# A change to a kernel

A Trainium2 kernel in Tile. Each change is traced through the code before it is run; then its result is given, and at the end why.

## The inputs

From the reference program:

~~~python
D_MODEL = 2048
BATCH = 1
SEQ = 256
DEPTH = 1
GLA_HEADS = 4
GLA_DK = 128
GLA_DV = 256
GLA_GATE_RANK = 16
GLA_GATE_NORM = 16.0
GLA_CHUNK = 64
SWA_Q_HEADS = 16
SWA_KV_HEADS = 4
SWA_GROUP = SWA_Q_HEADS // SWA_KV_HEADS
SWA_HEAD_DIM = 64
SWA_WINDOW = 128
SWA_BLOCK = 128
N_GROUPS = 4
EXPERTS_PER_GROUP = 16
N_EXPERTS = N_GROUPS * EXPERTS_PER_GROUP
EXPERT_TOP_K = 2
D_EXPERT = 256
RMS_EPS = 1e-6
GLA_QK_W = GLA_HEADS * GLA_DK
GLA_V_W = GLA_HEADS * GLA_DV
SWA_Q_W = SWA_Q_HEADS * SWA_HEAD_DIM
SWA_KV_W = SWA_KV_HEADS * SWA_HEAD_DIM
MIX_WIDTH = GLA_V_W + SWA_Q_W
IN_SPLITS = (GLA_QK_W, GLA_QK_W, GLA_V_W, GLA_V_W, GLA_GATE_RANK, SWA_Q_W, SWA_KV_W, SWA_KV_W)
IN_WIDTH = GLA_QK_W * 2 + GLA_V_W * 2 + GLA_GATE_RANK + SWA_Q_W + SWA_KV_W * 2
kernel_name = "hymba_gla_swa_sink_alibi_hmoe"
_drawn_inputs = setup_inputs
def setup_inputs(seed: int = 0) -> dict:
    key = jax.random.key(seed)
    ks = jax.random.split(key, 20)
    L, D = DEPTH, D_MODEL
    nrm = lambda k, shape, scale: jax.random.normal(k, shape, jnp.float32) * scale
    return {
        "x": nrm(ks[0], (BATCH, SEQ, D), 1.0),
        "norm_mix_g": 1.0 + nrm(ks[1], (L, D), 0.02),
        "w_in": nrm(ks[2], (L, D, IN_WIDTH), D ** -0.5),
        "w_gk_up": nrm(ks[3], (L, GLA_GATE_RANK, GLA_QK_W), GLA_GATE_RANK ** -0.5),
        "b_gk": nrm(ks[4], (L, GLA_QK_W), 0.1) + 2.0,
        "gla_norm_g": 1.0 + nrm(ks[5], (L, GLA_HEADS, GLA_DV), 0.02),
        "swa_sinks": nrm(ks[6], (L, SWA_Q_HEADS), 0.5),
        "w_out": nrm(ks[7], (L, MIX_WIDTH, D), MIX_WIDTH ** -0.5),
        "norm_ffn_g": 1.0 + nrm(ks[8], (L, D), 0.02),
        "w_group": nrm(ks[9], (L, D, N_GROUPS), D ** -0.5),
        "b_group": nrm(ks[10], (L, N_GROUPS), 0.01),
        "w_router": nrm(ks[11], (L, D, N_EXPERTS), D ** -0.5),
        "b_router": nrm(ks[12], (L, N_EXPERTS), 0.01),
        "w_gate": nrm(ks[13], (L, N_EXPERTS, D, D_EXPERT), D ** -0.5),
        "w_up": nrm(ks[14], (L, N_EXPERTS, D, D_EXPERT), D ** -0.5),
        "w_down": nrm(ks[15], (L, N_EXPERTS, D_EXPERT, D), D_EXPERT ** -0.5),
        "norm_final_g": 1.0 + nrm(ks[16], (D,), 0.02),
    }
def setup_inputs(seed=0):
    import zlib
    import numpy as np
    out = dict(_drawn_inputs(seed))
    spreads = {}
    factors = {'b_group': 8.0,
     'b_router': 10.019,
     'norm_final_g': 24.478,
     'gla_norm_g': 3.119,
     'swa_sinks': 3.733}
    for name, (base, spread) in spreads.items():
        noise = np.random.default_rng([zlib.crc32(name.encode()), seed]).standard_normal(out[name].shape)
        drawn = base * np.exp(spread * noise) if base else spread * noise
        out[name] = __import__('jax').numpy.asarray(drawn.astype(out[name].dtype))
    for name, factor in factors.items():
        out[name] = (out[name] * factor).astype(out[name].dtype)
    return out
~~~

## The kernel

This version passes the check below.

~~~python
from contextlib import ExitStack
import concourse.bass as bass
import concourse.tile as tile
from concourse import mybir
from concourse.masks import make_identity
from concourse._compat import with_exitstack
F32 = mybir.dt.float32
F32R = mybir.dt.float32r
BF16 = mybir.dt.bfloat16
U32 = mybir.dt.uint32
I32 = mybir.dt.int32
AF = mybir.ActivationFunctionType
OP = mybir.AluOpType
AX = mybir.AxisListType
PSUM = bass.MemoryType.PSUM
P = 128
T = 256
NT = T // P
D = 2048
KT = D // P
EPS = 1e-6
GH, GDK, GDV, GR, GC = 4, 128, 256, 16, 64
GATE_NORM = 16.0
SH, SKV, SHD, SW = 16, 4, 64, 128
NG, EPG, NE, DE = 4, 16, 64, 256
SLOTS = 32
EB = P // SLOTS
IW = 4624
NEG = -1.0e30
C_GQ, C_GK, C_GV, C_GR, C_GLR, C_SQ, C_SK, C_SV = 0, 512, 1024, 2048, 3072, 3088, 4112, 4368
_DBG = None
_MK = None
def mk(l):
    if _MK:
        _MK(l)
def dbg(tc, name, ap):
    if _DBG is not None:
        _DBG(tc, name, ap)
@with_exitstack
def hymba_kernel(ctx: ExitStack, tc, x, norm_mix_g, w_in, w_gk, gla_norm_g, swa_sinks, w_out, norm_ffn_g, ffn_g_route, w_route,
                 b_route, w_gate, w_up, w_down, norm_final_g, out):
    nc = tc.nc
    V, A, G, TE, SP = nc.vector, nc.scalar, nc.gpsimd, nc.tensor, nc.sync
    out = out[0]
    cst = ctx.enter_context(tc.tile_pool(name="cst", bufs=1))
    sm = ctx.enter_context(tc.tile_pool(name="sm", bufs=2))
    ps = ctx.enter_context(tc.tile_pool(name="ps", bufs=4, space=PSUM))
    def pool(name, side="left"):
        p = tc.tile_pool(name=name, bufs=1, side=side, reuse_waits="tile")
        return p, p.__enter__()
    def close(p):
        p[0].__exit__(None, None, None)
    NW1, NW2, NW3, NS, NT2 = 4, 2, 2, 3, 10
    W = {0: pool("w1")}
    pl_t2 = pool("t2")
    pl_pj = pool("pj")
    pl_acc = pool("acc", "right")
    pl_sp = pool("sp", "right")
    pl_xt = pool("xt", "right")
    def t2(shape, name, dt=F32):
        return pl_t2[1].tile(shape, dt, name=name, tag="t", bufs=NT2)
    def tg(shape, name, dt=F32):
        return pl_pj[1].tile(shape, dt, name=name, tag="g", bufs=6)
    def pacc(name, shape=(P, 512)):
        return ps.tile(list(shape), F32, name=name, tag="acc", bufs=4)
    def ptmp(name, shape=(P, 512)):
        return ps.tile(list(shape), F32, name=name, tag="tmp", bufs=4)
    def row(ap, n):
        return bass.AP(tensor=ap.tensor, offset=ap.offset, ap=[[0, P], [1, n]])
    ms = W[0][1].tile([P, 2, 8, T], F32R, name="ms", tag="w", bufs=NW1)
    G.memset(ms[:, 0, 0, 0:2].bitcast(F32), 0.0)
    msh, msl = ms[:, 0], ms[:, 1]
    acc = pl_acc[1].tile([P, NT, D], F32, name="acc")
    gmT = cst.tile([P, KT], F32, name="gmT")
    A.dma_start(gmT, norm_mix_g)
    def load_x(h):
        for t in range(NT):
            s = slice(h * (D // 2), (h + 1) * (D // 2))
            SP.dma_start(acc[:, t, s], x[t * P:(t + 1) * P, s])
    ident = cst.tile([P, P], F32, name="ident")
    make_identity(nc, ident)
    def raw(shape, name, ring=0):
        return W[ring][1].tile(shape, F32, name=name, tag="w", bufs=(NW1, NW2, NW3)[ring])
    def load_w(src, c0, n, k0, name):
        w = raw([P, 8, n], name)
        SP.dma_start(w, src[k0 * P:(k0 + 8) * P, c0:c0 + n].rearrange("(k p) c -> p k c", p=P))
        return w
    def split(w, k0, n, name):
        hl = pl_sp[1].tile([P, 2, 2, n], F32R, name=name, tag="s", bufs=NS)
        A.activation(hl[:, 0], w[:, k0:k0 + 2, :], AF.Copy)
        V.tensor_sub(hl[:, 1], w[:, k0:k0 + 2, :], hl[:, 0].bitcast(F32))
        return hl
    def passes(pt, ah, al, wh, wl, first, last):
        for i, (a, w) in enumerate(((ah, wh), (ah, wl), (al, wh))):
            TE.matmul(pt, a, w, start=first and i == 0, stop=last and i == 2)
    def product(pt, ah, al, src, c0, n, k0, first, last, name, w=None):
        if w is None:
            w = load_w(src, c0, n, k0, name)
        for q in range(4):
            hl = split(w, 2 * q, n, f"{name}s{q}")
            for t in range(NT):
                for k in range(2):
                    kk = 2 * q + k
                    s = slice(t * P, (t + 1) * P)
                    passes(pt[t], ah[:, kk, s], al[:, kk, s], hl[:, 0, k, :], hl[:, 1, k, :],
                           first and kk == 0, last and kk == 7)
    mk("xT")
    load_x(0)
    w0 = [load_w(w_in, C_GLR, 272, 0, "wig_0")]
    load_x(1)
    w0.append(load_w(w_in, C_GLR, 272, 8, "wig_1"))
    xh = pl_xt[1].tile([P, KT, T], F32R, name="xh")
    xl = pl_xt[1].tile([P, KT, T], F32R, name="xl")
    for k in range(KT):
        p = ptmp(f"pxt{k}")
        for t in range(NT):
            TE.transpose(p[:, t * P:(t + 1) * P], acc[:, t, k * P:(k + 1) * P], ident)
        A.activation(xh[:, k, :], p[:, :T], AF.Copy, scale=gmT[:, k:k + 1])
        V.scalar_tensor_tensor(xl[:, k, :], p[:, :T], gmT[:, k:k + 1], xh[:, k, :].bitcast(F32),
                               op0=OP.mult, op1=OP.subtract)
    mk("consts")
    mhalf = cst.tile([P, 8], F32, name="mhalf")
    V.memset(mhalf, -0.5)
    def rsqrt_mean(dst, ss, n, width):
        tmp = sm.tile([P, 2], F32, name="rs_tmp")
        V.tensor_scalar(tmp[:, :width], ss, 1.0 / n, EPS, op0=OP.mult, op1=OP.add)
        G.tensor_tensor(dst, tmp[:, :width], mhalf[:, :width], op=OP.pow)
    def squares(dst, src, name):
        j = t2([P, 512], name)
        A.activation(j, src, AF.Square, accum_out=dst)
    pj = pl_pj[1]
    m12 = pj.tile([P, 2 * P], F32, name="m12")
    m3 = pj.tile([P, P], F32, name="m3")
    aT = pj.tile([P, P], F32, name="aT")
    g16 = 1.0 / GATE_NORM
    G.memset(m12, 0.0)
    G.memset(m3, 0.0)
    G.memset(aT, 0.0)
    for c in range(2):
        s = slice(c * GC, (c + 1) * GC)
        G.memset(m12[s, P + c * GC:P + (c + 1) * GC], g16)
        G.affine_select(m12[s, P + c * GC:P + (c + 1) * GC], m12[s, P + c * GC:P + (c + 1) * GC],
                        pattern=[[1, GC]], compare_op=OP.is_ge, fill=0.0, base=0, channel_multiplier=-1)
        G.memset(m3[s, s], g16)
        G.affine_select(m3[s, s], m3[s, s], pattern=[[-1, GC]], compare_op=OP.is_gt, fill=0.0, base=0,
                        channel_multiplier=1)
        G.memset(aT[s, s], 1.0)
        G.affine_select(aT[s, s], aT[s, s], pattern=[[1, GC]], compare_op=OP.is_ge, fill=0.0, base=0,
                        channel_multiplier=-1)
        lo = slice(c * GC, c * GC + GC // 2)
        hi = slice(c * GC + GC // 2, (c + 1) * GC)
        V.tensor_scalar(m12[lo, s], m12[lo, P + c * GC:P + (c + 1) * GC], -g16, None, op0=OP.add)
        V.tensor_copy(m12[hi, s], m12[hi, P + c * GC:P + (c + 1) * GC])
    own = pj.tile([P, P], F32, name="own")
    G.memset(own, 1.0)
    G.affine_select(own, own, pattern=[[-1, P]], compare_op=OP.is_ge, fill=0.0, base=0, channel_multiplier=1)
    rel = pj.tile([P, P], F32, name="rel")
    G.iota(rel, pattern=[[-1, P]], base=P, channel_multiplier=1, allow_small_or_imprecise_dtypes=True)
    V.scalar_tensor_tensor(rel, own, -float(P), rel, op0=OP.mult, op1=OP.add)
    sinks = pj.tile([P, SH], F32, name="sinks")
    G.dma_start(sinks, row(swa_sinks, SH))
    gng = pj.tile([P, GH * GDV], F32, name="gng")
    G.dma_start(gng, row(gla_norm_g, GH * GDV))
    wgk = pj.tile([GR + 1, GH * GDK], F32, name="wgk")
    G.dma_start(wgk, w_gk)
    chunks = {"g": (C_GLR, 272), "s1": (C_SQ + 256, 512), "s2": (C_SQ + 768, 512), "sv": (C_SV, 256),
              "gk": (C_GK, 512), "gq": (C_GQ, 512), "r0": (C_GR, 512), "r1": (C_GR + 512, 512),
              "v0": (C_GV, 512), "v1": (C_GV + 512, 512)}
    gqk = pj.tile([P, NT, 1024], F32, name="gqk")
    gr = pj.tile([P, NT, 1024], F32, name="gr")
    sq = pj.tile([P, NT, 1024], F32, name="sq", tag="sqv", bufs=1)
    glr = pj.tile([P, NT, GR], F32, name="glr")
    glrT = pj.tile([GR + 1, T], F32, name="glrT")
    V.memset(glrT, 1.0)
    skd, sv = {}, {}
    def project(c):
        c0, n = chunks[c]
        pt = [pacc(f"pj{c}_{t}", (P, n)) for t in range(NT)]
        for half in range(2):
            product(pt, xh[:, 8 * half:8 * half + 8], xl[:, 8 * half:8 * half + 8], w_in, c0, n, 8 * half,
                    half == 0, half == 1, f"wi{c}_{half}", w0[half] if c == "g" else None)
        return pt
    def scaled(dst, src, t, r=None):
        A.activation(dst, src, AF.Copy, scale=(rx if r is None else r)[:, t:t + 1])
    def evac(c, pt):
        for t in range(NT):
            p = pt[t]
            if c == "g":
                scaled(glr[:, t, :], p[:, :GR], t)
                scaled(sq[:, t, 0:256], p[:, GR:GR + 256], t, rxs)
            elif c == "gk":
                scaled(gqk[:, t, 512:1024], p, t)
            elif c == "gq":
                scaled(gqk[:, t, 0:512], p, t, rxg)
            elif c in ("v0", "v1"):
                j = int(c[1])
                scaled(gv[:, t, j * 512:(j + 1) * 512], p, t)
            elif c in ("r0", "r1"):
                j = int(c[1])
                s = slice(j * 512, (j + 1) * 512)
                A.activation(gr[:, t, s], p, AF.Silu, scale=rx[:, t:t + 1])
                V.tensor_mul(gr[:, t, s], gr[:, t, s], gng[:, s])
            elif c == "s1":
                scaled(sq[:, t, 256:768], p, t, rxs)
            elif c == "s2":
                scaled(sq[:, t, 768:1024], p[:, 0:256], t, rxs)
                skd[t] = t2([P, SKV, 2, SHD], "skd")
                for j in range(2):
                    scaled(skd[t][:, :, j, :], p[:, 256:512].rearrange("p (k d) -> p k d", d=SHD), t)
            else:
                sv[t] = pj.tile([P, SKV * SHD], F32, name=f"sv{t}")
                scaled(sv[t], p, t)
    KD, QE, AT = {}, {}, {}
    dec = pj.tile([P, GH, 4], F32, name="dec")
    def gla_rates():
        p = ptmp("pglr")
        for t in range(NT):
            TE.transpose(p[:GR, t * P:(t + 1) * P], glr[:, t, :], ident)
        V.tensor_copy(glrT[:GR, :], p[:GR, :T])
    def gla_keys(t):
        z = ptmp(f"pz{t}")
        TE.matmul(z, glrT[:, t * P:(t + 1) * P], wgk, start=True, stop=True)
        na = t2([P, 512], "na")
        V.tensor_scalar(na, z, -1.0, None, op0=OP.mult)
        V.tensor_tensor(na, z, na, op=OP.min)
        A.activation(na, na, AF.Exp)
        A.activation(na, na, AF.Ln, bias=1.0)
        la = t2([P, 512], "la")
        V.scalar_tensor_tensor(la, z, 0.0, na, op0=OP.min, op1=OP.subtract)
        E = {}
        KI = t2([P, GH, P], "ki")
        for hp in range(2):
            E[hp] = t2([P, 2, 2, P], "e12")
            p = ptmp(f"pb{t}{hp}")
            for j in range(2):
                h = 2 * hp + j
                TE.matmul(p[:, j * 256:(j + 1) * 256], la[:, h * P:(h + 1) * P], m12, start=True, stop=True)
            p4 = p.rearrange("p (j v i) -> p j v i", j=2, v=2)
            A.activation(E[hp], p4, AF.Exp)
            A.activation(KI[:, 2 * hp:2 * hp + 2], p4[:, :, 0, :], AF.Exp, scale=-1.0)
            V.tensor_copy(dec[:, 2 * hp:2 * hp + 2, 2 * t:2 * t + 2], E[hp][:, :, 1, GC - 1::GC])
        p = ptmp(f"pd{t}")
        TE.matmul(p, m3, la, start=True, stop=True)
        KD[t] = tg([P, 512], "kd")
        A.activation(KD[t], p, AF.Exp)
        V.tensor_mul(KD[t], KD[t], gqk[:, t, 512:1024])
        p = ptmp(f"pk{t}")
        for h in range(GH):
            TE.transpose(p[:, h * P:(h + 1) * P], gqk[:, t, 512 + h * P:512 + (h + 1) * P], ident)
        V.tensor_mul(KI, p.rearrange("p (h i) -> p h i", h=GH), KI)
        p = ptmp(f"pq{t}")
        for h in range(GH):
            TE.transpose(p[:, h * P:(h + 1) * P], gqk[:, t, h * P:(h + 1) * P], ident)
        p4 = p.rearrange("p (h i) -> p h i", h=GH)
        QI = t2([P, GH, P], "qi")
        QE[t] = tg([P, GH, P], "qe")
        for hp in range(2):
            s = slice(2 * hp, 2 * hp + 2)
            V.tensor_mul(QI[:, s], p4[:, s], E[hp][:, :, 0, :])
            V.tensor_mul(QE[t][:, s], p4[:, s], E[hp][:, :, 1, :])
        p = ptmp(f"pa{t}")
        for h in range(GH):
            TE.matmul(p[:, h * P:(h + 1) * P], KI[:, h, :], QI[:, h, :], start=True, stop=True)
        AT[t] = tg([P, GH, P], "at")
        G.memset(AT[t], 0.0)
        V.copy_predicated(AT[t], aT.bitcast(U32)[:, None, :].to_broadcast([P, GH, P]),
                          p.rearrange("p (h i) -> p h i", h=GH))
    def gla_out(hp):
        S = {}
        def state(c):
            t, s = c // 2, slice((c % 2) * GC, (c % 2 + 1) * GC)
            S[c + 1] = t2([P, 2, GDV], f"S{c + 1}")
            p = ptmp(f"pkv{c}{hp}")
            for j in range(2):
                h = 2 * hp + j
                TE.matmul(p[:, j * GDV:(j + 1) * GDV], KD[t][s, h * P:(h + 1) * P],
                          gv[s, t, h * GDV:(h + 1) * GDV], start=True, stop=True)
            if c == 0:
                V.tensor_copy(S[1], p.rearrange("p (j v) -> p j v", j=2))
            else:
                for j in range(2):
                    V.scalar_tensor_tensor(S[c + 1][:, j, :], S[c][:, j, :], dec[:, 2 * hp + j, c:c + 1],
                                           p[:, j * GDV:(j + 1) * GDV], op0=OP.mult, op1=OP.add)
        def out_tile(t):
            p = ptmp(f"po{t}{hp}")
            for j in range(2):
                h = 2 * hp + j
                for c in range(2):
                    s = slice(c * GC, (c + 1) * GC)
                    o = p[s, j * GDV:(j + 1) * GDV]
                    first = t == 0 and c == 0
                    if not first:
                        TE.matmul(o, QE[t][:, h, s], S[2 * t + c][:, j, :], start=True, stop=False)
                    TE.matmul(o, AT[t][s, h, s], gv[s, t, h * GDV:(h + 1) * GDV], start=first, stop=True)
            oj = t2([P, GDV], "oj")
            sso = sm.tile([P, 2], F32, name="sso")
            for j in range(2):
                A.activation(oj, p[:, j * GDV:(j + 1) * GDV], AF.Square, accum_out=sso[:, j:j + 1])
            ro = sm.tile([P, 2], F32, name="ro")
            rsqrt_mean(ro, sso, GDV, 2)
            og = t2([P, 512], "og")
            for j in range(2):
                h = 2 * hp + j
                V.scalar_tensor_tensor(og[:, j * GDV:(j + 1) * GDV], p[:, j * GDV:(j + 1) * GDV],
                                       ro[:, j:j + 1], gr[:, t, h * GDV:(h + 1) * GDV], op0=OP.mult, op1=OP.mult)
            p = ptmp(f"pot{t}{hp}")
            for j in range(4):
                TE.transpose(p[:, j * P:(j + 1) * P], og[:, j * P:(j + 1) * P], ident)
            p3 = p.rearrange("p (k i) -> p k i", k=4)
            d = (slice(None), slice(hp * 4, hp * 4 + 4), slice(t * P, (t + 1) * P))
            A.activation(mgh[d], p3, AF.Copy)
            V.tensor_sub(mgl[d], p3, mgh[d].bitcast(F32))
        state(0)
        out_tile(0)
        state(1)
        state(2)
        out_tile(1)
    kT, qT = {}, {}
    def swa_keys():
        for t in range(NT):
            kT[t] = t2([P, SKV, P], "skT")
            p = ptmp(f"pskt{t}")
            for k in range(SKV):
                TE.transpose(p[:, k * P:(k + 1) * P], skd[t][:, k].rearrange("p j d -> p (j d)"), ident)
            A.activation(kT[t], p.rearrange("p (k i) -> p k i", k=SKV), AF.Copy)
    def swa_queries(kp):
        for t in range(NT):
            p = ptmp(f"psqt{t}{kp}")
            for j in range(4):
                TE.transpose(p[:, j * P:(j + 1) * P], sq[:, t, (kp * 4 + j) * P:(kp * 4 + j + 1) * P], ident)
            qT[t, kp] = t2([P, 4, P], "sqT")
            A.activation(qT[t, kp], p.rearrange("p (k i) -> p k i", k=4), AF.Copy)
    def swa_weights(kp, b, t, bias):
        n = f"{t}{kp}{b}"
        r = slice(b * SHD, (b + 1) * SHD)
        hs = slice(kp * 8 + b, kp * 8 + 8, 2)
        def scores(kt, name):
            p = ptmp(name)
            for m in range(4):
                TE.matmul(p[:, m * P:(m + 1) * P], qT[t, kp][r, m, :], kT[kt][r, kp * 2 + m // 2, :],
                          start=True, stop=True)
            return p.rearrange("p (h i) -> p h i", h=4)
        w = t2([P, 4, P], "sw")
        mx = sm.tile([P, 4], F32, name="smx")
        if t == 0:
            G.memset(w, NEG)
        else:
            A.activation(w, scores(0, "psp" + n), AF.Copy)
        V.copy_predicated(w, own.bitcast(U32)[:, None, :].to_broadcast([P, 4, P]), scores(t, "pso" + n))
        V.tensor_add(w, w, bias)
        V.tensor_reduce(mx, w, axis=AX.X, op=OP.max)
        V.tensor_tensor(mx, mx, sinks[:, hs], op=OP.max)
        ng = sm.tile([P, 4], F32, name="sng")
        V.tensor_scalar(ng, mx, -1.0, None, op0=OP.mult)
        es = sm.tile([P, 4], F32, name="ses")
        V.tensor_sub(es, sinks[:, hs], mx)
        A.activation(es, es, AF.Exp)
        den = sm.tile([P, 4], F32, name="sden")
        for h in range(4):
            A.activation(w[:, h, :], w[:, h, :], AF.Exp, bias=ng[:, h:h + 1], accum_out=den[:, h:h + 1])
        V.tensor_add(den, den, es)
        V.reciprocal(den, den)
        V.tensor_mul(w, w, den[:, :, None].to_broadcast([P, 4, P]))
        pp = ptmp("ppt" + n)
        for h in range(4):
            TE.transpose(pp[:, h * P:(h + 1) * P], w[:, h, :], ident)
        pT = t2([P, 4, P], "spT")
        A.activation(pT, pp.rearrange("p (h i) -> p h i", h=4), AF.Copy)
        if t == 0:
            return [(pT, t)]
        pb = t2([P, 4, P], "spB")
        G.affine_select(pb, pT, pattern=[[0, 4], [-1, P]], compare_op=OP.is_gt, fill=0.0, base=0,
                        channel_multiplier=1)
        G.affine_select(pT, pT, pattern=[[0, 4], [1, P]], compare_op=OP.is_ge, fill=0.0, base=0,
                        channel_multiplier=-1)
        return [(pb, 0), (pT, 1)]
    def swa(kp):
        bias = {}
        for b in range(2):
            bias[b] = t2([P, 4, P], "sbias")
            for m in range(4):
                G.tensor_scalar(bias[b][:, m, :], rel, -(2.0 ** (-8.0 * (kp * 8 + 2 * m + b + 1) / SH)), 0.0,
                                op0=OP.mult, op1=OP.add)
        for t in range(NT):
            parts = [swa_weights(kp, b, t, bias[b]) for b in range(2)]
            pv = ptmp(f"ppv{t}{kp}")
            for b in range(2):
                r = slice(b * SHD, (b + 1) * SHD)
                for g in range(2):
                    kv = kp * 2 + g
                    for i, (pr, kt) in enumerate(parts[b]):
                        TE.matmul(pv[r, g * 256:(g + 1) * 256], sv[kt][:, kv * SHD:(kv + 1) * SHD],
                                  pr[:, 2 * g:2 * g + 2, :], start=(i == 0), stop=(i == len(parts[b]) - 1))
            d = (slice(None), slice(kp * 4, kp * 4 + 4), slice(t * P, (t + 1) * P))
            p3 = pv.rearrange("p (a i) -> p a i", a=4)
            A.activation(msh[d], p3, AF.Copy)
            V.tensor_sub(msl[d], p3, msh[d].bitcast(F32))
    mk("proj_s")
    pg = project("g")
    ssq = cst.tile([P, NT, 4], F32, name="ssq")
    for t in range(NT):
        for q in range(4):
            squares(ssq[:, t, q:q + 1], acc[:, t, q * 512:(q + 1) * 512], "jx")
    ssx = cst.tile([P, NT], F32, name="ssx")
    V.tensor_reduce(ssx, ssq, axis=AX.X, op=OP.add)
    rx = cst.tile([P, NT], F32, name="rx")
    rsqrt_mean(rx, ssx, D, NT)
    rxg = cst.tile([P, NT], F32, name="rxg")
    V.tensor_scalar(rxg, rx, GDK ** -0.5, None, op0=OP.mult)
    rxs = cst.tile([P, NT], F32, name="rxs")
    V.tensor_scalar(rxs, rx, SHD ** -0.5, None, op0=OP.mult)
    evac("g", pg)
    for c in ("s1", "s2", "sv"):
        evac(c, project(c))
    mk("gla_rates")
    gla_rates()
    mk("swa_keys")
    swa_keys()
    mk("swa_queries0")
    swa_queries(0)
    mk("swa0")
    swa(0)
    mk("proj_gk")
    evac("gk", project("gk"))
    mk("swa_queries1")
    swa_queries(1)
    mk("swa1")
    swa(1)
    mk("proj_gq")
    evac("gq", project("gq"))
    mk("gla_keys0")
    gla_keys(0)
    mk("gla_keys1")
    gla_keys(1)
    mk("proj_r0")
    evac("r0", project("r0"))
    mk("proj_r1")
    evac("r1", project("r1"))
    gv = pj.tile([P, NT, 1024], F32, name="gv", tag="sqv", bufs=1)
    mk("proj_v0")
    evac("v0", project("v0"))
    mk("proj_v1")
    last = project("v1")
    close(pl_xt)
    pl_mg = pool("mg", "right")
    mgh = pl_mg[1].tile([P, 8, T], F32R, name="mgh")
    mgl = pl_mg[1].tile([P, 8, T], F32R, name="mgl")
    mk("gla_out0")
    gla_out(0)
    evac("v1", last)
    mk("gla_out1")
    gla_out(1)
    close(pl_pj)
    def out_chunk(half, cc, mh, ml):
        pt = [pacc(f"po{half}{cc}_{t}") for t in range(NT)]
        product(pt, mh, ml, w_out, cc * 512, 512, 8 - 8 * half, True, True, f"wo{half}{cc}")
        for t in range(NT):
            a = acc[:, t, cc * 512:(cc + 1) * 512]
            V.tensor_add(a, a, pt[t])
    mk("wout0")
    for cc in range(4):
        out_chunk(0, cc, msh, msl)
    mk("late")
    pl_rt = pool("rt")
    rt = pl_rt[1]
    pl_hg = pool("hg")
    W[1] = pool("w2")
    hgp = pl_hg[1].tile([P, NT, KT, P], F32, name="hgp")
    gT = rt.tile([P, KT], F32, name="gT")
    G.dma_start(gT, norm_ffn_g.rearrange("(p k) -> p k", k=KT))
    gR = rt.tile([P, 16], F32, name="gR")
    G.dma_start(gR, ffn_g_route)
    wr = rt.tile([P, 16, NG + NE], F32, name="wr")
    G.dma_start(wr, w_route)
    V.tensor_mul(wr, wr, gR[:, :, None].to_broadcast([P, 16, NG + NE]))
    brt = rt.tile([P, NG + NE], F32, name="brt")
    G.dma_start(brt, row(b_route, NG + NE))
    lg = [ptmp(f"plg{t}") for t in range(NT)]
    ssq2 = rt.tile([P, NT, 4], F32, name="ssq2")
    for cc in range(4):
        mk(f"wout1_{cc}")
        out_chunk(1, cc, mgh, mgl)
        mk(f"rt_{cc}")
        for t in range(NT):
            a = acc[:, t, cc * 512:(cc + 1) * 512]
            squares(ssq2[:, t, cc:cc + 1], a, "j2")
            hc = t2([P, 4, P], "hc")
            V.tensor_copy(hc.rearrange("t g (j p) -> t (g j) p", p=32), a.rearrange("t (p k) -> t k p", k=KT))
            G.tensor_copy(hgp[:, t, :, cc * 32:(cc + 1) * 32], hc.rearrange("t g (j p) -> t (g j) p", p=32))
            p = ptmp(f"phg{cc}{t}")
            for g in range(4):
                TE.transpose(p[:, g * P:(g + 1) * P], hc[:, g, :], ident)
            hT = t2([P, 4, P], "hT")
            A.activation(hT, p.rearrange("p (g i) -> p g i", g=4), AF.Copy)
            for g in range(4):
                TE.matmul(lg[t][:, :NG + NE], hT[:, g, :], wr[:, cc * 4 + g, :], start=(cc == 0 and g == 0),
                          stop=(cc == 3 and g == 3))
    for t in range(NT): dbg(tc, f"h{t}", acc[:, t])
    close(pl_mg)
    close(pl_sp)
    W[2] = pool("w3", "right")
    pl_mo = pool("mo", "right")
    mk("routing")
    ssh = rt.tile([P, NT], F32, name="ssh")
    V.tensor_reduce(ssh, ssq2, axis=AX.X, op=OP.add)
    rh = rt.tile([P, NT], F32, name="rh")
    rsqrt_mean(rh, ssh, D, NT)
    L = t2([P, NT, NG + NE], "L")
    for t in range(NT):
        V.scalar_tensor_tensor(L[:, t, :], lg[t][:, :NG + NE], rh[:, t:t + 1], brt, op0=OP.mult, op1=OP.add)
    gl = L[:, :, 0:NG]
    el = L[:, :, NG:]
    dbg(tc, "L", L.rearrange("p t e -> p (t e)"))
    gmx = rt.tile([P, NT], F32, name="gmx")
    V.tensor_reduce(gmx, gl, axis=AX.X, op=OP.max)
    gmb = gmx[:, :, None].to_broadcast([P, NT, NG])
    r4 = rt.tile([P, NT, NG], F32, name="r4")
    for g in range(NG):
        V.memset(r4[:, :, g:g + 1], float(NG - g))
    oh4 = rt.tile([P, NT, NG], F32, name="oh4")
    V.tensor_tensor(oh4, gl, gmb, op=OP.is_equal)
    V.tensor_mul(oh4, oh4, r4)
    wm = rt.tile([P, NT], F32, name="wm")
    V.tensor_reduce(wm, oh4, axis=AX.X, op=OP.max)
    V.tensor_tensor(oh4, r4, wm[:, :, None].to_broadcast([P, NT, NG]), op=OP.is_equal)
    ge = rt.tile([P, NT, NG], F32, name="ge")
    V.tensor_sub(ge, gl, gmb)
    A.activation(ge, ge, AF.Exp)
    gp = rt.tile([P, NT], F32, name="gp")
    V.tensor_reduce(gp, ge, axis=AX.X, op=OP.add)
    V.reciprocal(gp, gp)
    pen = rt.tile([P, NT, NG], F32, name="pen")
    V.tensor_scalar(pen, oh4, -1.0, -NEG, op0=OP.add, op1=OP.mult)
    em = t2([P, NT, NE], "em")
    V.tensor_tensor(em.rearrange("p t (g e) -> p t g e", g=NG), el.rearrange("p t (g e) -> p t g e", g=NG),
                    pen[:, :, :, None].to_broadcast([P, NT, NG, EPG]), op=OP.add)
    m8 = rt.tile([P, NT, 8], F32, name="m8")
    i8 = rt.tile([P, NT, 8], U32, name="i8")
    for t in range(NT):
        V.max(m8[:, t, :], em[:, t, :])
        V.max_index(i8[:, t, :], m8[:, t, :], em[:, t, :])
    idx = rt.tile([P, NT, 2], F32, name="idx")
    V.tensor_copy(idx, i8[:, :, 0:2])
    e2 = rt.tile([P, NT], F32, name="e2")
    V.tensor_sub(e2, m8[:, :, 1], m8[:, :, 0])
    A.activation(e2, e2, AF.Exp)
    cw = rt.tile([P, NT, 2], F32, name="cw")
    V.tensor_scalar(cw[:, :, 1], e2, 1.0, None, op0=OP.add)
    V.reciprocal(cw[:, :, 1], cw[:, :, 1])
    V.tensor_mul(cw[:, :, 0], cw[:, :, 1], gp)
    V.tensor_mul(cw[:, :, 1], cw[:, :, 0], e2)
    io = rt.tile([P, NE], F32, name="io")
    G.iota(io, pattern=[[1, NE]], base=0, channel_multiplier=0, allow_small_or_imprecise_dtypes=True)
    A1 = t2([P, NT, 2, NE], "A1")
    C1 = t2([P, NT, 2, NE], "C1")
    for t in range(NT):
        for j in range(2):
            V.tensor_scalar(A1[:, t, j, :], io, idx[:, t, j:j + 1], None, op0=OP.is_equal)
            V.tensor_scalar(C1[:, t, j, :], io, idx[:, t, j:j + 1], cw[:, t, j:j + 1], op0=OP.is_equal, op1=OP.mult)
    As = t2([P, NT, NE], "As")
    Cs = rt.tile([P, NT, NE], F32, name="Cs")
    V.tensor_add(As, A1[:, :, 0, :], A1[:, :, 1, :])
    V.tensor_add(Cs, C1[:, :, 0, :], C1[:, :, 1, :])
    Ab = rt.tile([P, NT, NE], BF16, name="Ab")
    V.tensor_copy(Ab, As)
    before = rt.tile([P, P], BF16, name="before")
    G.memset(before, 1.0)
    G.affine_select(before, before, pattern=[[1, P]], compare_op=OP.is_gt, fill=0.0, base=0, channel_multiplier=-1)
    ones = rt.tile([P, P], BF16, name="ones")
    G.memset(ones, 1.0)
    pp = ptmp("ppos")
    TE.matmul(pp[:, 0:NE], before, Ab[:, 0, :], start=True, stop=True)
    TE.matmul(pp[:, NE:2 * NE], ones, Ab[:, 0, :], start=True, stop=False)
    TE.matmul(pp[:, NE:2 * NE], before, Ab[:, 1, :], start=False, stop=True)
    pos = rt.tile([P, NT, NE], F32, name="pos")
    V.scalar_tensor_tensor(pos, pp[:, :NT * NE].rearrange("p (t e) -> p t e", t=NT), 1.0, As, op0=OP.add, op1=OP.mult)
    dbg(tc, "pos", pos.rearrange("p t e -> p (t e)"))
    dbg(tc, "Cs", Cs.rearrange("p t e -> p (t e)"))
    mk("over")
    pn = ptmp("pcnt")
    for t in range(NT):
        TE.matmul(pn[:NE, :P], Ab[:, t, :], ones, start=(t == 0), stop=(t == NT - 1))
    more = t2([NE, P], "more")
    V.tensor_scalar(more, pn[:NE, :P], float(SLOTS), None, op0=OP.is_gt)
    for m in range(2, T // SLOTS):
        V.scalar_tensor_tensor(more, pn[:NE, :P], float(m * SLOTS), more, op0=OP.is_gt, op1=OP.add)
    moreb = t2([NE, P], "moreb", BF16)
    V.tensor_copy(moreb, more)
    upto = rt.tile([NE, NE], BF16, name="upto")
    G.memset(upto, 1.0)
    G.affine_select(upto, upto, pattern=[[1, NE]], compare_op=OP.is_ge, fill=0.0, base=0, channel_multiplier=-1)
    pe = ptmp("pend")
    TE.matmul(pe[:, 0:NE], moreb, before[:NE, :NE], start=True, stop=True)
    TE.matmul(pe[:, NE:2 * NE], moreb, upto, start=True, stop=True)
    span = rt.tile([P, 2, NE], F32, name="span")
    V.tensor_copy(span, pe[:, :2 * NE].rearrange("p (j e) -> p j e", j=2))
    nmore = rt.tile([P, 1], I32, name="nmore")
    V.tensor_copy(nmore, span[:, 1, NE - 1:NE])
    turn = rt.tile([P, 1], F32, name="turn")
    V.memset(turn, 0.0)
    mk("moe")
    iosl = rt.tile([P, SLOTS], F32, name="iosl")
    G.iota(iosl, pattern=[[1, SLOTS]], base=1, channel_multiplier=0, allow_small_or_imprecise_dtypes=True)
    id4 = rt.tile([P, SLOTS], F32, name="id4")
    G.memset(id4, 0.0)
    for j in range(4):
        G.affine_select(id4, id4, pattern=[[-1, SLOTS]], compare_op=OP.not_equal, fill=1.0, base=-j * SLOTS,
                        channel_multiplier=1)
    mo = pl_mo[1].tile([P, 2, 4, 256], F32, name="mo")
    hn = [0]
    XT, OC, Y4 = {}, {}, {}
    GB = 2
    GS = GB * SLOTS
    def gather(b):
        w4 = mo[:, b % 2].rearrange("p a b -> p (a b)")
        oh = w4[:, 0:NT * GS].rearrange("p (t e s) -> p t e s", t=NT, e=GB)
        e0 = b * GB
        for t in range(NT):
            V.tensor_tensor(oh[:, t], iosl[:, None, :].to_broadcast([P, GB, SLOTS]),
                            pos[:, t, e0:e0 + GB, None].to_broadcast([P, GB, SLOTS]), op=OP.is_equal)
            V.tensor_scalar(oh[:, t], oh[:, t], rh[:, t:t + 1], None, op0=OP.mult)
        XT[b] = [t2([P, 8, GS], f"XT{b}") for _ in range(2)]
        for kg in range(2):
            p = ptmp(f"pxg{b}_{kg}")
            for j in range(8):
                for t in range(NT):
                    TE.matmul(p[:, j * GS:(j + 1) * GS], hgp[:, t, kg * 8 + j, :],
                              oh[:, t].rearrange("p e s -> p (e s)"), start=(t == 0), stop=(t == NT - 1))
            V.tensor_tensor(XT[b][kg], p.rearrange("p (k i) -> p k i", k=8),
                            gT[:, kg * 8:kg * 8 + 8, None].to_broadcast([P, 8, GS]), op=OP.mult)
    def places(b):
        w4 = mo[:, b % 2].rearrange("p a b -> p (a b)")
        oc = w4[:, 128:128 + NT * P].rearrange("p (t e s) -> p t e s", t=NT, e=EB)
        e0 = b * EB
        for t in range(NT):
            V.tensor_tensor(oc[:, t], iosl[:, None, :].to_broadcast([P, EB, SLOTS]),
                            pos[:, t, e0:e0 + EB, None].to_broadcast([P, EB, SLOTS]), op=OP.is_equal)
            V.tensor_tensor(oc[:, t], oc[:, t], Cs[:, t, e0:e0 + EB, None].to_broadcast([P, EB, SLOTS]), op=OP.mult)
        p = ptmp(f"poc{b}")
        for t in range(NT):
            TE.transpose(p[:, t * P:(t + 1) * P], oc[:, t].rearrange("p e s -> p (e s)"), ident)
        OC[b] = w4[:, 384:640].rearrange("p (t i) -> p t i", t=NT)
        A.activation(OC[b], p[:, :T].rearrange("p (t i) -> p t i", t=NT), AF.Copy)
    rings = [0] * NW1 + [1] * NW2 + [2] * NW3
    nth = [0]
    def loads(e, n):
        ws = []
        for src, k in ((w_gate, KT), (w_up, KT), (w_down, 2)):
            w = raw([P, k, DE * KT // k], f"w{len(ws)}_{n}", rings[nth[0] % len(rings)])
            nth[0] += 1
            SP.dma_start(w, src[bass.ds(e, 1)].rearrange("o (p k) f -> (o p) k f", k=k))
            ws.append(w)
        return ws
    def expert(XTe, wg, wu, wd, y4, slot, n):
        gu = pacc("pgu" + n)
        for xw, w in enumerate((wg, wu)):
            for i in range(4):
                for j in range(4):
                    TE.matmul(gu[j * 32:(j + 1) * 32, xw * DE:(xw + 1) * DE], XTe(4 * j + i), w[:, 4 * j + i, :],
                              start=(i == 0), stop=(i == 3), tile_position=(0, j * 32))
        gs = t2([P, 2, 2, P], "gs")
        A.activation(gs, gu.rearrange("q (x p f) -> q x f p", x=2, f=2), AF.Copy)
        pt = ptmp("pgt" + n)
        for xw in range(2):
            for f in range(2):
                c = (xw * 2 + f) * SLOTS
                TE.matmul(pt[:, c:c + SLOTS], gs[:, xw, f, :], id4, start=True, stop=True)
        hs = mo[:, hn[0] % 2, 3, 0:64].rearrange("p (f s) -> p f s", f=2)
        hn[0] += 1
        pt4 = pt[:, :4 * SLOTS].rearrange("p (x f s) -> p x f s", x=2, f=2)
        A.activation(hs, pt4[:, 0], AF.Silu)
        V.tensor_mul(hs, hs, pt4[:, 1])
        y = pacc("py" + n)
        for f in range(2):
            for j in range(4):
                TE.matmul(y[j * 32:(j + 1) * 32, :], hs[:, f, :], wd[:, f, j * 512:(j + 1) * 512],
                          start=(f == 0), stop=(f == 1), tile_position=(0, j * 32))
        for j in range(4):
            d = y4[j][slot * 32:(slot + 1) * 32, :]
            if j % 2:
                V.tensor_copy(d, y[j * 32:(j + 1) * 32, :])
            else:
                A.activation(d, y[j * 32:(j + 1) * 32, :], AF.Copy)
    def combine(y4, oc, n):
        for t in range(NT):
            for cc in range(4):
                p = pacc(f"pc{n}_{cc}{t}")
                TE.matmul(p, oc[:, t, :], y4[cc], start=True, stop=True)
                a = acc[:, t, cc * 512:(cc + 1) * 512]
                V.tensor_add(a, a, p)
    def xslice(b, s):
        return lambda k: XT[b][k // 8][:, k % 8, s * SLOTS:(s + 1) * SLOTS]
    mk("gather0")
    gather(0)
    for e in range(NE):
        mk(f"e{e}")
        b, s = divmod(e, EB)
        if s == 0:
            Y4[b] = [t2([P, 512], "Y") for _ in range(4)]
        w = loads(e, str(e))
        expert(xslice(e // GB, e % GB), *w, Y4[b], s, str(e))
        if e % GB == 0 and e + GB < NE:
            gather(e // GB + 1)
        if s == 1:
            places(b)
        if s == EB - 1:
            combine(Y4[b], OC[b], str(b))
    mk('overflow')
    nreg = nc.values_load(nmore[0:1, 0:1], min_val=0, max_val=2 * T // SLOTS)
    with tc.For_i(0, nreg, 1):
        sel = rt.tile([P, NE], F32, name="osel", bufs=2)
        V.tensor_scalar(sel, span[:, 1, :], turn, None, op0=OP.is_gt)
        V.scalar_tensor_tensor(sel, span[:, 0, :], turn, sel, op0=OP.is_le, op1=OP.mult)
        one = rt.tile([P, 8], F32, name="oone", bufs=2)
        oj = rt.tile([P, NE], F32, name="ojunk", bufs=2)
        def pick(src, d):
            V.scalar_tensor_tensor(oj, src, 1.0, sel, op0=OP.mult, op1=OP.mult, accum_out=one[:, d:d + 1])
        pick(io, 0)
        pick(span[:, 0, :], 1)
        for t in range(NT):
            pick(pos[:, t, :], 2 + t)
            pick(Cs[:, t, :], 4 + t)
        ei = rt.tile([P, 1], I32, name="oei", bufs=2)
        V.tensor_copy(ei, one[:, 0:1])
        ev = nc.values_load(ei[0:1, 0:1], engines=[mybir.EngineType.SP], min_val=0, max_val=NE - 1)
        V.tensor_scalar(one[:, 6:7], turn, one[:, 1:2], 1.0, op0=OP.subtract, op1=OP.add)
        oh = rt.tile([P, NT, SLOTS], F32, name="ooh", bufs=2)
        oc = rt.tile([P, NT, SLOTS], F32, name="ooc", bufs=2)
        for t in range(NT):
            V.scalar_tensor_tensor(one[:, 2 + t:3 + t], one[:, 6:7], -float(SLOTS), one[:, 2 + t:3 + t],
                                   op0=OP.mult, op1=OP.add)
            V.tensor_scalar(oc[:, t], iosl, one[:, 2 + t:3 + t], one[:, 4 + t:5 + t], op0=OP.is_equal, op1=OP.mult)
            V.tensor_scalar(oh[:, t], iosl, one[:, 2 + t:3 + t], rh[:, t:t + 1], op0=OP.is_equal, op1=OP.mult)
        xto = t2([P, KT, SLOTS], "oxt")
        p = ptmp("opx")
        for k in range(KT):
            for t in range(NT):
                TE.matmul(p[:, k * SLOTS:(k + 1) * SLOTS], hgp[:, t, k, :], oh[:, t], start=(t == 0), stop=(t == NT - 1))
        V.tensor_tensor(xto, p.rearrange("p (k s) -> p k s", k=KT), gT[:, :, None].to_broadcast([P, KT, SLOTS]),
                        op=OP.mult)
        p = ptmp("opc")
        for t in range(NT):
            TE.transpose(p[:SLOTS, t * P:(t + 1) * P], oc[:, t], ident)
        oct_ = t2([SLOTS, NT, P], "ooct")
        A.activation(oct_, p[:SLOTS, :T].rearrange("p (t i) -> p t i", t=NT), AF.Copy)
        w = loads(ev, "o")
        y4 = [t2([P, 512], "oY") for _ in range(4)]
        expert(lambda k: xto[:, k, :], *w, y4, 0, "o")
        combine([y[:SLOTS] for y in y4], oct_, "o")
        V.tensor_scalar(turn, turn, 1.0, None, op0=OP.add)
    mk("final")
    gfn = [t2([P, 512], "gfn") for _ in range(4)]
    for q in range(4):
        G.dma_start(gfn[q], row(norm_final_g[q * 512:(q + 1) * 512], 512))
    for t in range(NT):
        ssf = sm.tile([P, 4], F32, name="ssf")
        for q in range(4):
            squares(ssf[:, q:q + 1], acc[:, t, q * 512:(q + 1) * 512], "jf")
        sf = sm.tile([P, 1], F32, name="sf")
        V.tensor_reduce(sf, ssf, axis=AX.X, op=OP.add)
        rf = sm.tile([P, 1], F32, name="rf")
        rsqrt_mean(rf, sf, D, 1)
        for q in range(4):
            a = acc[:, t, q * 512:(q + 1) * 512]
            V.scalar_tensor_tensor(a, a, rf, gfn[q], op0=OP.mult, op1=OP.mult)
            SP.dma_start(out[t * P:(t + 1) * P, q * 512:(q + 1) * 512], a)
    for p in (pl_mo, W[2], pl_acc, W[1], pl_hg, pl_rt, pl_t2, W[0]):
        close(p)
_OUTS = [((1, 256, 2048), "float32")]
def _layout(i):
    import numpy as np
    i = {k: np.ascontiguousarray(v) for k, v in i.items()}
    route = np.concatenate([i["w_group"][0], i["w_router"][0]], axis=1)
    route = route.reshape(4, 32, 4, 4, NG + NE).transpose(3, 1, 0, 2, 4).reshape(P, 16, NG + NE)
    return {
        "x": i["x"][0],
        "norm_mix_g": i["norm_mix_g"][0].reshape(KT, P).T,
        "w_in": i["w_in"][0],
        "w_gk": np.concatenate([i["w_gk_up"][0], i["b_gk"]], axis=0),
        "gla_norm_g": i["gla_norm_g"].reshape(-1),
        "swa_sinks": i["swa_sinks"][0],
        "w_out": i["w_out"][0],
        "norm_ffn_g": i["norm_ffn_g"][0],
        "ffn_g_route": i["norm_ffn_g"][0].reshape(4, 32, 4, 4).transpose(3, 1, 0, 2).reshape(P, 16),
        "w_route": route,
        "b_route": np.concatenate([i["b_group"][0], i["b_router"][0]]),
        "w_gate": i["w_gate"][0],
        "w_up": i["w_up"][0],
        "w_down": i["w_down"][0],
        "norm_final_g": i["norm_final_g"],
    }
def kernel(**inputs):
    import numpy as _np
    import concourse.bacc as _bacc
    import concourse.tile as _tile
    from concourse import mybir as _mybir
    from concourse.bass_utils import run_bass_kernel_spmd as _run
    nc = _bacc.Bacc("TRN2", target_bir_lowering=False, num_devices=1)
    arrays, args = {}, []
    for name, a in _layout(inputs).items():
        a = _np.ascontiguousarray(a)
        arrays[f"in_{name}_dram"] = a
        args.append(nc.dram_tensor(f"in_{name}_dram", a.shape, _mybir.dt.from_np(a.dtype), kind="ExternalInput").ap())
    for i, (shape, dtype) in enumerate(_OUTS):
        dt = _mybir.dt.from_np(_np.dtype(dtype))
        args.append(nc.dram_tensor(f"out_{i}_dram", shape, dt, kind="ExternalOutput").ap())
    with _tile.TileContext(nc) as tc:
        hymba_kernel(tc, *args)
    r = _run(nc, [arrays], core_ids=[0])
    got = tuple(r.results[0][f"out_{i}_dram"] for i in range(len(_OUTS)))
    return got[0]
~~~

## The check

Each version is built for the chip and then run in the instruction-level simulator with its race detector on. The run must end, and the outputs must be finite and agree with the reference within bounds. A version can fail by a data race, a semaphore race, a deadlock, NaN or inf, wrong values, a read of memory that it has not written, or a refusal by the build. The simulator fills memory that was never written with NaN and refuses most reads of bytes that still belong to an earlier tile. Tile gives a tile its slot at its first write; tiles of one tag take their slots in the order in which the code first writes them, while other ready work may be reordered; a deadlock over slots is found when the kernel is built.

## Change 1, to the kernel above

~~~diff
--- before.py
+++ after.py
@@ -50,17 +50,19 @@
         return p, p.__enter__()
     def close(p):
         p[0].__exit__(None, None, None)
-    NW1, NW2, NW3, NS, NT2 = 4, 2, 2, 3, 10
+    NW1, NW2, NW3, NW4, N8, N2, N2F = 4, 1, 2, 1, 3, 6, 4
     W = {0: pool("w1")}
     pl_t2 = pool("t2")
     pl_pj = pool("pj")
     pl_acc = pool("acc", "right")
-    pl_sp = pool("sp", "right")
+    pl_u8 = pool("u8", "right")
     pl_xt = pool("xt", "right")
     def t2(shape, name, dt=F32):
-        return pl_t2[1].tile(shape, dt, name=name, tag="t", bufs=NT2)
+        return pl_t2[1].tile(shape, dt, name=name, tag="t", bufs=N2)
     def tg(shape, name, dt=F32):
-        return pl_pj[1].tile(shape, dt, name=name, tag="g", bufs=6)
+        return pl_pj[1].tile(shape, dt, name=name, tag="g", bufs=10)
+    def u8(shape, name, dt=F32):
+        return pl_u8[1].tile(shape, dt, name=name, tag="u", bufs=N8)
     def pacc(name, shape=(P, 512)):
         return ps.tile(list(shape), F32, name=name, tag="acc", bufs=4)
     def ptmp(name, shape=(P, 512)):
@@ -80,13 +82,13 @@
     ident = cst.tile([P, P], F32, name="ident")
     make_identity(nc, ident)
     def raw(shape, name, ring=0):
-        return W[ring][1].tile(shape, F32, name=name, tag="w", bufs=(NW1, NW2, NW3)[ring])
+        return W[ring][1].tile(shape, F32, name=name, tag="w", bufs=(NW1, NW2, NW3, NW4)[ring])
     def load_w(src, c0, n, k0, name):
         w = raw([P, 8, n], name)
         SP.dma_start(w, src[k0 * P:(k0 + 8) * P, c0:c0 + n].rearrange("(k p) c -> p k c", p=P))
         return w
     def split(w, k0, n, name):
-        hl = pl_sp[1].tile([P, 2, 2, n], F32R, name=name, tag="s", bufs=NS)
+        hl = u8([P, 2, 2, n], name, F32R)
         A.activation(hl[:, 0], w[:, k0:k0 + 2, :], AF.Copy)
         V.tensor_sub(hl[:, 1], w[:, k0:k0 + 2, :], hl[:, 0].bitcast(F32))
         return hl
@@ -115,7 +117,7 @@
         p = ptmp(f"pxt{k}")
         for t in range(NT):
             TE.transpose(p[:, t * P:(t + 1) * P], acc[:, t, k * P:(k + 1) * P], ident)
-        A.activation(xh[:, k, :], p[:, :T], AF.Copy, scale=gmT[:, k:k + 1])
+        xe = A.activation(xh[:, k, :], p[:, :T], AF.Copy, scale=gmT[:, k:k + 1])
         V.scalar_tensor_tensor(xl[:, k, :], p[:, :T], gmT[:, k:k + 1], xh[:, k, :].bitcast(F32),
                                op0=OP.mult, op1=OP.subtract)
     mk("consts")
@@ -318,7 +320,7 @@
     kT, qT = {}, {}
     def swa_keys():
         for t in range(NT):
-            kT[t] = t2([P, SKV, P], "skT")
+            kT[t] = tg([P, SKV, P], "skT")
             p = ptmp(f"pskt{t}")
             for k in range(SKV):
                 TE.transpose(p[:, k * P:(k + 1) * P], skd[t][:, k].rearrange("p j d -> p (j d)"), ident)
@@ -328,7 +330,7 @@
             p = ptmp(f"psqt{t}{kp}")
             for j in range(4):
                 TE.transpose(p[:, j * P:(j + 1) * P], sq[:, t, (kp * 4 + j) * P:(kp * 4 + j + 1) * P], ident)
-            qT[t, kp] = t2([P, 4, P], "sqT")
+            qT[t, kp] = tg([P, 4, P], "sqT")
             A.activation(qT[t, kp], p.rearrange("p (k i) -> p k i", k=4), AF.Copy)
     def swa_weights(kp, b, t, bias):
         n = f"{t}{kp}{b}"
@@ -398,7 +400,8 @@
     mk("proj_s")
     pg = project("g")
     ssq = cst.tile([P, NT, 4], F32, name="ssq")
-    for t in range(NT):
+    with tc.issue_after(xe.ins):
+      for t in range(NT):
         for q in range(4):
             squares(ssq[:, t, q:q + 1], acc[:, t, q * 512:(q + 1) * 512], "jx")
     ssx = cst.tile([P, NT], F32, name="ssx")
@@ -442,6 +445,7 @@
     mk("proj_v1")
     last = project("v1")
     close(pl_xt)
+    W[1] = pool("w2", "right")
     pl_mg = pool("mg", "right")
     mgh = pl_mg[1].tile([P, 8, T], F32R, name="mgh")
     mgl = pl_mg[1].tile([P, 8, T], F32R, name="mgl")
@@ -464,13 +468,14 @@
     pl_rt = pool("rt")
     rt = pl_rt[1]
     pl_hg = pool("hg")
-    W[1] = pool("w2")
+    W[2] = pool("w3")
+    pl_wr = pool("wr", "right")
     hgp = pl_hg[1].tile([P, NT, KT, P], F32, name="hgp")
     gT = rt.tile([P, KT], F32, name="gT")
     G.dma_start(gT, norm_ffn_g.rearrange("(p k) -> p k", k=KT))
     gR = rt.tile([P, 16], F32, name="gR")
     G.dma_start(gR, ffn_g_route)
-    wr = rt.tile([P, 16, NG + NE], F32, name="wr")
+    wr = pl_wr[1].tile([P, 16, NG + NE], F32, name="wr")
     G.dma_start(wr, w_route)
     V.tensor_mul(wr, wr, gR[:, :, None].to_broadcast([P, 16, NG + NE]))
     brt = rt.tile([P, NG + NE], F32, name="brt")
@@ -496,10 +501,9 @@
                 TE.matmul(lg[t][:, :NG + NE], hT[:, g, :], wr[:, cc * 4 + g, :], start=(cc == 0 and g == 0),
                           stop=(cc == 3 and g == 3))
     for t in range(NT): dbg(tc, f"h{t}", acc[:, t])
+    close(pl_wr)
     close(pl_mg)
-    close(pl_sp)
-    W[2] = pool("w3", "right")
-    pl_mo = pool("mo", "right")
+    W[3] = pool("w4", "right")
     mk("routing")
     ssh = rt.tile([P, NT], F32, name="ssh")
     V.tensor_reduce(ssh, ssq2, axis=AX.X, op=OP.add)
@@ -606,10 +610,10 @@
     for j in range(4):
         G.affine_select(id4, id4, pattern=[[-1, SLOTS]], compare_op=OP.not_equal, fill=1.0, base=-j * SLOTS,
                         channel_multiplier=1)
-    mo = pl_mo[1].tile([P, 2, 4, 256], F32, name="mo")
+    mo = u8([P, 2, 4, 256], "mo")
     hn = [0]
     XT, OC, Y4 = {}, {}, {}
-    GB = 2
+    GB = EB
     GS = GB * SLOTS
     def gather(b):
         w4 = mo[:, b % 2].rearrange("p a b -> p (a b)")
@@ -619,18 +623,19 @@
             V.tensor_tensor(oh[:, t], iosl[:, None, :].to_broadcast([P, GB, SLOTS]),
                             pos[:, t, e0:e0 + GB, None].to_broadcast([P, GB, SLOTS]), op=OP.is_equal)
             V.tensor_scalar(oh[:, t], oh[:, t], rh[:, t:t + 1], None, op0=OP.mult)
-        XT[b] = [t2([P, 8, GS], f"XT{b}") for _ in range(2)]
-        for kg in range(2):
+        XT[b] = u8([P, KT, GS], f"XT{b}")
+        for kg in range(4):
             p = ptmp(f"pxg{b}_{kg}")
-            for j in range(8):
+            for j in range(4):
                 for t in range(NT):
-                    TE.matmul(p[:, j * GS:(j + 1) * GS], hgp[:, t, kg * 8 + j, :],
+                    TE.matmul(p[:, j * GS:(j + 1) * GS], hgp[:, t, kg * 4 + j, :],
                               oh[:, t].rearrange("p e s -> p (e s)"), start=(t == 0), stop=(t == NT - 1))
-            V.tensor_tensor(XT[b][kg], p.rearrange("p (k i) -> p k i", k=8),
-                            gT[:, kg * 8:kg * 8 + 8, None].to_broadcast([P, 8, GS]), op=OP.mult)
+            k4 = slice(kg * 4, kg * 4 + 4)
+            V.tensor_tensor(XT[b][:, k4, :], p.rearrange("p (k i) -> p k i", k=4),
+                            gT[:, k4, None].to_broadcast([P, 4, GS]), op=OP.mult)
     def places(b):
         w4 = mo[:, b % 2].rearrange("p a b -> p (a b)")
-        oc = w4[:, 128:128 + NT * P].rearrange("p (t e s) -> p t e s", t=NT, e=EB)
+        oc = w4[:, 256:256 + NT * P].rearrange("p (t e s) -> p t e s", t=NT, e=EB)
         e0 = b * EB
         for t in range(NT):
             V.tensor_tensor(oc[:, t], iosl[:, None, :].to_broadcast([P, EB, SLOTS]),
@@ -639,9 +644,9 @@
         p = ptmp(f"poc{b}")
         for t in range(NT):
             TE.transpose(p[:, t * P:(t + 1) * P], oc[:, t].rearrange("p e s -> p (e s)"), ident)
-        OC[b] = w4[:, 384:640].rearrange("p (t i) -> p t i", t=NT)
+        OC[b] = w4[:, 512:768].rearrange("p (t i) -> p t i", t=NT)
         A.activation(OC[b], p[:, :T].rearrange("p (t i) -> p t i", t=NT), AF.Copy)
-    rings = [0] * NW1 + [1] * NW2 + [2] * NW3
+    rings = [0] * NW1 + [1] * NW2 + [2] * NW3 + [3] * NW4
     nth = [0]
     def loads(e, n):
         ws = []
@@ -689,7 +694,7 @@
                 a = acc[:, t, cc * 512:(cc + 1) * 512]
                 V.tensor_add(a, a, p)
     def xslice(b, s):
-        return lambda k: XT[b][k // 8][:, k % 8, s * SLOTS:(s + 1) * SLOTS]
+        return lambda k: XT[b][:, k, s * SLOTS:(s + 1) * SLOTS]
     mk("gather0")
     gather(0)
     for e in range(NE):
@@ -699,9 +704,9 @@
             Y4[b] = [t2([P, 512], "Y") for _ in range(4)]
         w = loads(e, str(e))
         expert(xslice(e // GB, e % GB), *w, Y4[b], s, str(e))
-        if e % GB == 0 and e + GB < NE:
-            gather(e // GB + 1)
-        if s == 1:
+        if s == 1 and b + 1 < NE // EB:
+            gather(b + 1)
+        if s == 2:
             places(b)
         if s == EB - 1:
             combine(Y4[b], OC[b], str(b))
@@ -764,7 +769,7 @@
             a = acc[:, t, q * 512:(q + 1) * 512]
             V.scalar_tensor_tensor(a, a, rf, gfn[q], op0=OP.mult, op1=OP.mult)
             SP.dma_start(out[t * P:(t + 1) * P, q * 512:(q + 1) * 512], a)
-    for p in (pl_mo, W[2], pl_acc, W[1], pl_hg, pl_rt, pl_t2, W[0]):
+    for p in (W[3], W[1], pl_u8, pl_acc, W[2], pl_hg, pl_rt, pl_t2, W[0]):
         close(p)
 _OUTS = [((1, 256, 2048), "float32")]
 def _layout(i):
~~~

### Trace

1. Hunks in order.
 - Constants: tag "t" goes from 10 to 6 slots, tag "g" from 6 to 10. Pool "sp" (tag "s", 3 slots) becomes "u8" (tag "u", 3 slots).
 - `raw` learns a ring 3, and `split` takes its tile from `u8`.
 - `xe = A.activation(...)` keeps a handle, and the `jx` squares run under `tc.issue_after(xe.ins)`.
 - `skT` and `sqT` move from "t" to "g".
 - `W[1]` opens on the right after `close(pl_xt)`, `W[2]` on the left in "late", and `W[3]` on the right after `close(pl_mg)`. `wr` gets its own pool.
 - `mo` and `XT` move to tag "u"; `GB` becomes 4; the `oh`, `oc` and `OC` columns move; `gather` and `places` run at s==1 and s==2.
 - `rings` and the closing order change.

2. Space, first phase, KiB per partition. Before: w1 64, t2 20, pj 48.25, acc 16, sp 24, xt 32 = 204.25. After: 64 + 12 + 56.25 + 16 + 24 + 32 = 204.25. The 8 taken from "t" went to "g". After `close(pl_xt)`, w2 (one 16 KiB slot) and mg (two 8 KiB tiles) fill xt's 32, so the sum stays equal.

3. Space in "late", where wr, mg, w2 and w3 are all open. Left: w1 65536, t2 12288, hg 2·16·128·4 = 16384, w3 32768 = 126976. Right: acc 16384, u8 24576, w2 16384, mg 16384, wr 16·68·4 = 4352 = 78080. Together 205056.
 rt, padded to 32 bytes: gT, gR, brt 416; ssq2, ssh, rh 96; seven group tiles 224; m8, i8 128; idx, e2, cw 96; io 256; Cs 512; Ab, before, ones 768; pos 512; upto 128; span 512; nmore, turn 64; iosl, id4 256; the six double-buffered overflow tiles 512+64+512+64+512+512 = 2176. Sum 6144.
 cst is 64+512+32+32+4·32 = 768, and sm is ten names ·2·32 = 640. Total 205056+6144+768+640 = 212608. The Trainium skill puts the usable partition at about 208 KiB (224 less 16 of descriptor scratch), which is 212992. It fits with a few hundred bytes spare. This is narrow, and any reserve of the builder is unseen.

4. Space in routing: left 126976+6144, right 16384+24576+16384+16384 = 73728, plus 1408 = 208256. This closes.

5. Pool stacks. Right opens acc, u8, xt; xt closes; then w2, mg, wr open; wr and mg close in that order; then w4 opens. The end closes `W[3], W[1], pl_u8, pl_acc`. Left opens w1, t2, pj; pj closes; then rt, hg, w3. The end closes `W[2], pl_hg, pl_rt, pl_t2, W[0]`. Both are last-in first-out. `wr`'s last reader, the `lg[t]` matmul, stands before `close(pl_wr)`.

6. Can tag "t" deadlock with 6 slots? Live tiles in code order:
 - `swa`, t=1: two biases, then w, pT, pb for b=0. When w dies at the transposes, bias0 is already past its last `tensor_add`. At b=1: pT, pb of b=0, bias1, w = 4; after the add pT and pb join, giving at most 5.
 - t=0: two biases, pT of b=0, w and pT of b=1 = 5.
 - `gla_keys`: na, la; then la, E0, KI, E1, QI = 5.
 - `gla_out`: S1, S2, S3, oj, og = 5 at most.
 - Routing: A1, C1, As = 3, plus em or L at worst = 5.
 - MoE: four Y and one gs = 5. XT is no longer in this tag. The next block's Y waits for `combine`, which stands earlier in the code.

7. Overflow loop, same tag: oxt, ooct, gs and four oY are 7 names. Is 7 the live count? oxt's last reader is the `gu` matmul, which precedes the first write of gs; gs's last reader is the `pt` matmul, which precedes the first oY write. So the peak is ooct + four oY = 5. In the final part gfn·4 + jf = 5. No wait points forward in the code.

8. Tag "g", 10 slots, in order of first write: skT0, skT1, sqT(0,0), sqT(1,0), sqT(0,1), sqT(1,1), KD0, QE0, AT0, KD1, QE1, AT1. The 11th and 12th need freed slots. All skT and sqT readers are in `swa(0)` and `swa(1)`, before `gla_keys`. Six KD/QE/AT stay to the end, so this closes.

9. Tag "u", 3 slots. The largest tile is a split at n=512, 2·2·512·4 = 8 KiB; mo is 2·4·256·4 = 8 KiB and XT 16·128·4 = 8 KiB. During the products all three slots serve splits, as NS=3 did. Splits end with `out_chunk(1, 3)`, before `gather(0)`. Then mo holds one slot and XT[0], XT[1] two. XT[2] is first written at e=5 (b=1, s=1); XT[0]'s last reader is e=3. XT[15] is written at e=57, after XT[13]'s last read at e=55. No deadlock.

10. mo columns per parity of 1024: oh takes NT·GS = 256 → 0:256, oc 256:512, OC 512:768, hs `[..., 3, 0:64]` → 768:832. They are disjoint. OC of b=0 is read by `combine` at e=3 and rewritten at e=10, an ordinary tracked reuse.

11. `gather` indices: GS=128, four j of 128 columns fill 512 fp32, one bank. Each j finishes t=0,1 before the next j starts, so a start that clears the bank's bits leaves finished data standing; the Trainium skill says bits, not data, are cleared. k = kg·4+j runs 0..15 and `XT[b][:, k4, :]` matches `gT[:, k4, None]`. Column e·32+s matches `s * SLOTS:(s + 1) * SLOTS`, with (e//4, e%4). The VectorE product has one PSUM input and a 4-byte output to SBUF, which is legal. The last `gather(15)` comes at b=14, and b=15 is skipped.

12. `places(b)` at s==2 precedes `combine` at s==3, so `OC[b]` is defined. `GB` is used nowhere else with the old value 2: the `expert` call in the loop over `e` passes through `xslice`.

13. Rings: 4+1+2+1 = 8 entries. e=0 takes 0,0,0; e=1 takes 0,1,2; e=2 takes 2,3,0. Three consecutive entries never hit a one-slot ring twice, so an expert never waits on itself. After 192 loads, 192 % 8 = 0, so overflow takes ring 0 three times in 4 slots. `ms` left ring 0 after wout0.

14. `issue_after`: xe is the k=15 copy into `xh` on ScalarE, earlier in the code than the squares, so the added edge points backwards and makes no cycle. The squares read `acc`, already loaded for the transposes. The six-space `for` indentation parses.

15. Do w2, w4 or wr meet bytes of an old tile? Their first writes are DMAs by Tile into pools opened with `reuse_waits="tile"`; w2 overlies xt, whose last readers are in `project("v1")`, and w4 overlies mg/wr after their closes. Releases depend on all earlier accessors, so the writes wait.

16. Weighing: no live count, index or pool order fails. The riskiest point is the 212608-byte total in "late", which closes under about 208 KiB. The riskiest new access is `XT[b]` sharing three slots with mo, closed by `if s == 1 and b + 1 < NE // EB`, which stands after the last read of XT[b-1]. The forecast is a pass, with refusal for space as the main doubt.

Verdict before the run: it passes the check (chance of passing: 84 in 100).

### Result

The version passed the check.

## Why change 1 passed

A near version deadlocked:

~~~text
DeadlockException: Deadlock detected!
Tile sw_812 (needed by I-814, InstMemset from kernel.py::348) is waiting for a slot of tag 't' of pool 't2' (bufs=6); all of that tag's slots are held by sbias_802, sbias_807, skT_774, skT_781, sqT_793, sqT_800.
Tile gv_1784 (needed by I-1911, InstActivation from kernel.py::186) is waiting for a slot of tag 'sqv' of pool 'pj' (bufs=1); all of that tag's slots are held by sq_220.
Tile wo03_2389 (needed by I-2390, InstDMACopy from kernel.py::88) is waiting for a slot of tag 'w' of pool 'w1' (bufs=4); all of that tag's slots are held by ms_82, wo00_2191, wo01_2257, wo02_2323.
[cut]
~~~

From that version to this one:

~~~diff
--- before.py
+++ after.py
@@ -321,5 +321,5 @@
     def swa_keys():
         for t in range(NT):
-            kT[t] = t2([P, SKV, P], "skT")
+            kT[t] = tg([P, SKV, P], "skT")
             p = ptmp(f"pskt{t}")
             for k in range(SKV):
@@ -331,5 +331,5 @@
             for j in range(4):
                 TE.transpose(p[:, j * P:(j + 1) * P], sq[:, t, (kp * 4 + j) * P:(kp * 4 + j + 1) * P], ident)
-            qT[t, kp] = t2([P, 4, P], "sqT")
+            qT[t, kp] = tg([P, 4, P], "sqT")
             A.activation(qT[t, kp], p.rearrange("p (k i) -> p k i", k=4), AF.Copy)
     def swa_weights(kp, b, t, bias):
~~~

Tag "t" of `pl_t2` shrinks to six slots, and the near version runs out of them at the start of `swa(0)`. Two `sbias` tiles are written before either head half runs, and both stay live because the t=1 pass still reads them.

The near version left `skT` and `sqT` in the same tag. Its message lists exactly `sbias_802, sbias_807, skT_774, skT_781, sqT_793, sqT_800`: two of each, six of six. The stalled write is `sw_812`, an `InstMemset`, which is `G.memset(w, NEG)` at t=0. Every held tile has readers after that write: `scores` still reads keys and queries, `V.tensor_add(w, w, bias)` the biases. None can be released. The `sqv` and `w` waits are likely behind it.

Here `kT[t] = tg([P, SKV, P], "skT")` and `qT[t, kp] = tg([P, 4, P], "sqT")` move those four tiles out, so `swa` holds at most four slots of "t". The ten slots of "g" take twelve first writes; the 11th and 12th, QE1 and AT1, need slots freed from among the keys and queries, whose last readers stand in `swa(0)` and `swa(1)`, earlier in the code. In the kernel before the change, `NT2` of 10 protected the old placement.

The deciding rule, that a tile takes its slot at its first write and waits while all of its tag's slots are held, comes from the check's statement and the message.

On a chip. No chip run of this version is shown, and a pass in the simulator leaves that open.

The trace in hindsight. The forecast was right. Steps 6 and 8 decided it: tag "t" is counted without keys and queries, tag "g" with them.

Step 6 overcounts in several places, each time on the safe side. "la, E0, KI, E1, QI = 5" should be 4: la's last reader is the `m3` matmul, before QI's first write. "w and pT of b=1 = 5" should be 4: the transposes read w before pT is written. At t=1 "at most 5" is a loose bound for 4: bias1 dies at the add and w at the transposes, before pT and pb join. In `gla_out`, S1's last reader is in `state(1)`, before S3's first write, so S1, S2 and S3 are never live together. In routing, L and em have their last readers before A1's first write, so the count there is 3, not 5.

Step 15 is false in "w4 overlies mg/wr": by the right stack's order w4's 16384 bytes equal mg's 16384, so it does not reach wr.

The totals 212608 and 208256 recount correctly. Step 3 left the builder's reserve unseen; the pass settles that doubt, since the space was accepted.

To carry over. When a tag's slot count is cut, list the tiles live at each first write of that tag, including long-lived ones such as keys, queries and biases whose readers come later. Do the same for the tag that receives the moved tiles.
